# Start-up reordering of a two-layer encoder kernel: first weight splits moved to the vector engine, lower bounds, squares, layer mean and rotary angles rescheduled, pool slot order changed

A Trainium2 kernel in raw Bass, reviewed for correctness before it was run.

## The reference

~~~python
import jax, jax.numpy as jnp
from jax import lax
import numpy as np
D_MODEL = 1024
BATCH = 1
SEQ = 512
DEPTH = 2
D_MIX = 1024
DA_HEADS = 4
DA_HEAD_DIM = 64
DA_V_DIM = 2 * DA_HEAD_DIM
DA_QK = DA_HEADS * 2 * DA_HEAD_DIM
DA_WIDTH = DA_HEADS * DA_V_DIM
HG_HEADS = 4
HG_K_DIM = 128
HG_V_DIM = 128
HG_K = HG_HEADS * HG_K_DIM
HG_WIDTH = HG_HEADS * HG_V_DIM
IN_SIZES = (DA_QK, DA_QK, DA_WIDTH, HG_K, HG_K, HG_K, HG_WIDTH, HG_WIDTH)
D_IN = DA_QK * 2 + DA_WIDTH + HG_K * 3 + HG_WIDTH * 2
D_FF = 2816
CONV_WIDTH = 3
ROPE_THETA = 10000.0
Q_BLOCK = 128
CHUNK = 64
EPS = 1e-6
EXP_CLAMP = 30.0
kernel_name = "hybrid_diffattn_hgrn2_convglu_encoder"
def rms_norm(x, g):
    xf = x.astype(jnp.float32)
    y = xf * lax.rsqrt(jnp.mean(xf * xf, axis=-1, keepdims=True) + EPS)
    return (y * g.astype(jnp.float32)).astype(x.dtype)
def rope_tables(positions):
    half = DA_HEAD_DIM // 2
    inv_freq = ROPE_THETA ** (-jnp.arange(half, dtype=jnp.float32) / half)
    ang = positions.astype(jnp.float32)[:, None, None, :, None] * inv_freq
    return jnp.cos(ang), jnp.sin(ang)
def apply_rope(t, cos, sin):
    tf = t.astype(jnp.float32)
    t1, t2 = jnp.split(tf, 2, axis=-1)
    return jnp.concatenate([t1 * cos - t2 * sin, t2 * cos + t1 * sin], axis=-1).astype(t.dtype)
def split_cols(p, sizes):
    idx = []
    acc = 0
    for s in sizes[:-1]:
        acc += s
        idx.append(acc)
    return jnp.split(p, idx, axis=-1)
def to_heads(t, n_heads):
    b, s, _ = t.shape
    return t.reshape(b, s, n_heads, -1).transpose(0, 2, 1, 3)
def diff_attention(q, k, v, cos, sin, q_g, k_g, lam, lam_init, out_g):
    b, s, _ = q.shape
    q = rms_norm(q.reshape(b, s, DA_HEADS, 2, DA_HEAD_DIM), q_g)
    k = rms_norm(k.reshape(b, s, DA_HEADS, 2, DA_HEAD_DIM), k_g)
    q = apply_rope(q.transpose(0, 2, 3, 1, 4), cos, sin) * (DA_HEAD_DIM ** -0.5)
    k = apply_rope(k.transpose(0, 2, 3, 1, 4), cos, sin)
    v = to_heads(v, DA_HEADS)
    n_blocks = s // Q_BLOCK
    qb = jnp.moveaxis(q.reshape(b, DA_HEADS, 2, n_blocks, Q_BLOCK, DA_HEAD_DIM), 3, 0)
    def block(qi):
        scores = jnp.einsum('bhcqd,bhckd->bhcqk', qi, k).astype(jnp.float32)
        probs = jax.nn.softmax(scores, axis=-1)
        weights = probs[:, :, 0] - lam * probs[:, :, 1]
        return jnp.einsum('bhqk,bhkv->bhqv', weights.astype(v.dtype), v)
    o = lax.map(block, qb)
    o = o.transpose(1, 0, 3, 2, 4).reshape(b, s, DA_HEADS, DA_V_DIM)
    o = rms_norm(o, out_g) * (1.0 - lam_init)
    return o.reshape(b, s, DA_WIDTH)
def gla_chunk_scan(q, k, v, log_f):
    b, h, s, dk = q.shape
    dv = v.shape[-1]
    n = s // CHUNK
    def chunks(t):
        return jnp.moveaxis(t.reshape(b, h, n, CHUNK, t.shape[-1]), 2, 0)
    qc, kc, vc = chunks(q), chunks(k), chunks(v)
    bc = jnp.cumsum(chunks(log_f), axis=-2)
    mask = jnp.tril(jnp.ones((CHUNK, CHUNK), dtype=bool))[:, :, None]
    def step(state, inp):
        q_, k_, v_, b_ = inp
        diff = b_[:, :, :, None, :] - b_[:, :, None, :, :]
        decay = jnp.where(mask, jnp.exp(jnp.where(mask, diff, 0.0)), 0.0)
        scores = jnp.einsum('bhtd,bhsd,bhtsd->bhts', q_, k_, decay)
        b_last = b_[:, :, -1:, :]
        o = (jnp.einsum('bhts,bhsv->bhtv', scores, v_)
             + jnp.einsum('bhtd,bhdv->bhtv', q_ * jnp.exp(b_), state))
        state = (jnp.exp(b_last)[:, :, 0, :, None] * state
                 + jnp.einsum('bhsd,bhsv->bhdv', k_ * jnp.exp(b_last - b_), v_))
        return state, o
    state0 = jnp.zeros((b, h, dk, dv), jnp.float32)
    _, o = lax.scan(step, state0, (qc, kc, vc, bc))
    return jnp.moveaxis(o, 0, 2).reshape(b, h, s, dv)
def hgrn2_bidirectional(q, z_fwd, z_bwd, inp, gate, lb_fwd, lb_bwd, out_g):
    b, s, _ = q.shape
    qh = to_heads(q, HG_HEADS).astype(jnp.float32)
    ih = to_heads(inp, HG_HEADS).astype(jnp.float32)
    def gates(z, lb):
        zh = to_heads(z, HG_HEADS).astype(jnp.float32)
        lbh = lb.astype(jnp.float32).reshape(HG_HEADS, 1, HG_K_DIM)
        log_f = jax.nn.log_sigmoid(zh) + jnp.log1p(lbh * jnp.exp(jnp.minimum(-zh, EXP_CLAMP)))
        log_f = jnp.minimum(log_f, 0.0)
        key = (1.0 - lbh) * jax.nn.sigmoid(-zh)
        return key, log_f
    k_f, lf_f = gates(z_fwd, lb_fwd)
    k_b, lf_b = gates(z_bwd, lb_bwd)
    o_fwd = gla_chunk_scan(qh, k_f, ih, lf_f)
    flip = lambda t: jnp.flip(t, axis=2)
    o_bwd = flip(gla_chunk_scan(flip(qh), flip(k_b), flip(ih), flip(lf_b)))
    o = (o_fwd + o_bwd).transpose(0, 2, 1, 3).astype(q.dtype)
    g = gate.reshape(b, s, HG_HEADS, HG_V_DIM)
    o = rms_norm(o, out_g) * jax.nn.silu(g)
    return o.reshape(b, s, HG_WIDTH)
def conv_glu_ffn(h, w_up, conv_w, conv_b, w_down):
    u = h @ w_up
    up = jnp.pad(u, ((0, 0), (1, 1), (0, 0)))
    u = conv_w[0] * up[:, :-2] + conv_w[1] * up[:, 1:-1] + conv_w[2] * up[:, 2:] + conv_b
    a, v = jnp.split(u, 2, axis=-1)
    return (jax.nn.silu(a) * v) @ w_down
def setup_inputs(seed: int = 0) -> dict:
    key = jax.random.key(seed)
    ks = jax.random.split(key, 24)
    f32 = jnp.float32
    nrm = lambda k, shape, scale: jax.random.normal(k, shape, f32) * scale
    gain = lambda k, shape: 1.0 + 0.02 * jax.random.normal(k, shape, f32)
    x = jax.random.normal(ks[0], (BATCH, SEQ, D_MODEL), f32)
    offsets = jax.random.randint(ks[1], (BATCH, 1), 0, 1024, dtype=jnp.int32)
    positions = (jnp.arange(SEQ, dtype=jnp.int32)[None, :] + offsets).astype(jnp.int32)
    return {
        "x": x,
        "positions": positions,
        "mix_norm_g": gain(ks[2], (DEPTH, D_MODEL)),
        "w_in": nrm(ks[3], (DEPTH, D_MODEL, D_IN), D_MODEL ** -0.5),
        "q_norm_g": gain(ks[4], (DEPTH, DA_HEAD_DIM)),
        "k_norm_g": gain(ks[5], (DEPTH, DA_HEAD_DIM)),
        "lam_q1": nrm(ks[6], (DEPTH, DA_HEAD_DIM), 0.1),
        "lam_k1": nrm(ks[7], (DEPTH, DA_HEAD_DIM), 0.1),
        "lam_q2": nrm(ks[8], (DEPTH, DA_HEAD_DIM), 0.1),
        "lam_k2": nrm(ks[9], (DEPTH, DA_HEAD_DIM), 0.1),
        "diff_out_g": gain(ks[10], (DEPTH, DA_V_DIM)),
        "hg_lb_logits": nrm(ks[11], (DEPTH, 2, HG_K), 0.5),
        "hg_out_g": gain(ks[12], (DEPTH, HG_V_DIM)),
        "w_out": nrm(ks[13], (DEPTH, D_MIX, D_MODEL), D_MIX ** -0.5),
        "ffn_norm_g": gain(ks[14], (DEPTH, D_MODEL)),
        "w_up": nrm(ks[15], (DEPTH, D_MODEL, 2 * D_FF), D_MODEL ** -0.5),
        "conv_w": nrm(ks[16], (DEPTH, CONV_WIDTH, 2 * D_FF), CONV_WIDTH ** -0.5),
        "conv_b": nrm(ks[17], (DEPTH, 2 * D_FF), 0.02),
        "w_down": nrm(ks[18], (DEPTH, D_FF, D_MODEL), D_FF ** -0.5),
    }
def reference(x, positions, mix_norm_g, w_in, q_norm_g, k_norm_g, lam_q1, lam_k1, lam_q2, lam_k2,
              diff_out_g, hg_lb_logits, hg_out_g, w_out, ffn_norm_g, w_up, conv_w, conv_b, w_down):
    cos, sin = rope_tables(positions)
    p = jax.nn.softmax(hg_lb_logits.astype(jnp.float32), axis=0)
    lower_bounds = jnp.clip(jnp.cumsum(p, axis=0) - p[0:1], 0.0, 1.0 - 1e-4)
    for l in range(DEPTH):
        h = rms_norm(x, mix_norm_g[l])
        proj = h @ w_in[l]
        da_q, da_k, da_v, hg_q, hg_zf, hg_zb, hg_i, hg_g = split_cols(proj, IN_SIZES)
        lam_init = 0.8 - 0.6 * float(np.exp(-0.3 * l))
        lam = (jnp.exp(jnp.sum(lam_q1[l].astype(jnp.float32) * lam_k1[l].astype(jnp.float32)))
               - jnp.exp(jnp.sum(lam_q2[l].astype(jnp.float32) * lam_k2[l].astype(jnp.float32)))
               + lam_init)
        y_a = diff_attention(da_q, da_k, da_v, cos, sin, q_norm_g[l], k_norm_g[l], lam, lam_init, diff_out_g[l])
        y_b = hgrn2_bidirectional(hg_q, hg_zf, hg_zb, hg_i, hg_g,
                                  lower_bounds[l, 0], lower_bounds[l, 1], hg_out_g[l])
        x = x + jnp.concatenate([y_a, y_b.astype(y_a.dtype)], axis=-1) @ w_out[l]
        x = x + conv_glu_ffn(rms_norm(x, ffn_norm_g[l]), w_up[l], conv_w[l], conv_b[l], w_down[l])
    return x
_drawn_inputs = setup_inputs
def setup_inputs(seed=0):
    import zlib
    import numpy as np
    out = dict(_drawn_inputs(seed))
    spreads = {}
    factors = {'q_norm_g': 4.876,
     'k_norm_g': 4.176,
     'lam_q2': 5.402,
     'diff_out_g': 3.582,
     'hg_out_g': 5.563,
     'ffn_norm_g': 2.987,
     'conv_b': 3.035}
    for name, (base, spread) in spreads.items():
        noise = np.random.default_rng([zlib.crc32(name.encode()), seed]).standard_normal(out[name].shape)
        drawn = base * np.exp(spread * noise) if base else spread * noise
        out[name] = __import__('jax').numpy.asarray(drawn.astype(out[name].dtype))
    for name, factor in factors.items():
        out[name] = (out[name] * factor).astype(out[name].dtype)
    return out
~~~

## The kernel before

This version passed the check below.

Parts that the change does not touch are left out, as marked.

~~~python
from contextlib import ExitStack
import numpy as np
import concourse.bass as bass
from concourse import mybir
F32 = mybir.dt.float32
F32R = mybir.dt.float32r
I32 = mybir.dt.int32
U8 = mybir.dt.uint8
ALU = mybir.AluOpType
ACT = mybir.ActivationFunctionType
AX = mybir.AxisListType
P = 128
D = 1024
S = 512
DEPTH = 2
HEADS = 4
HD = 64
DFF = 2816
EPS = 1e-6
KT = D // P
TT = S // P
FT = DFF // P
UNIT = KT * P
N_IN, N_OUT, N_UP, N_DOWN = 32, 8, 2 * FT, FT
U_OUT = N_IN
U_UP = U_OUT + N_OUT
U_DOWN = U_UP + N_UP
UNITS = U_DOWN + N_DOWN
ROWS = FT - 4
U_TAIL = U_DOWN + ROWS
PARTS = {"dq": 0, "dk": 1, "dv": 2, "hq": 3, "zf": 4, "zb": 5, "hi": 6, "hg": 7}
ORDER = [("zf", 0), ("zf", 1), ("zb", 0), ("zb", 1), ("hq", 0), ("hq", 1),
# ... lines 33 to 36 left out
SLOTS = N_IN + N_OUT
AT = {unit: u for u, unit in enumerate(ORDER)}
GATES = [unit for unit in ORDER if unit[0] in ("zf", "zb")]
ROPES = [unit for unit in ORDER if unit[0] in ("dk", "dq")]
LEVELS = 11
ITEMS = 2 * (LEVELS + 1)
STEPS = 16
FIRST_ITEM, FIRST_STEP = 7, 17
STATS = {13: ("dk", 0), 14: ("dq", 0), 18: ("dk", 1), 19: ("dq", 1), 20: ("hgo", 0), 21: ("dk", 2), 22: ("dq", 2),
         23: ("hgo", 1), 24: ("dao", 0), 25: ("dk", 3), 26: ("dq", 3), 27: ("dao", 1), 30: ("dao", 2),
         31: ("hgo", 2), 32: ("hgo", 3), 34: ("dao", 3)}
JOB = {job: j for j, job in enumerate(STATS.values())}
OUT_HEADS = [("dao", 0), ("dao", 1), ("dao", 2), ("hgo", 0), ("hgo", 1), ("hgo", 2), ("hgo", 3), ("dao", 3)]
FINISH = {31: (0, 1), 32: (2, 3), 33: (4, 5), 34: (6, 7)}
LATE = 34
# ... lines 52 to 72 left out
X_BANK = [2, 3, 0, 1, 4, 5, 7, 6]
LEAD_HIGH = 6
C_IDENT = 0
C_MEAN_D = C_IDENT + P
C_MEAN_H = C_MEAN_D + P
C_FREQ = C_MEAN_H + P
C_LAM = C_FREQ + 1
C_OML = C_LAM + DEPTH
C_EPS = C_OML + DEPTH
C_LN8 = C_EPS + 1
NC = C_LN8 + 1
R_MIXG, R_FFNG, R_QG, R_KG, R_DAG, R_HGG = 0, 8, 16, 17, 18, 19
R_LAM = 20
R_QS, R_KS = 24, 25
R_CONV = 26
NR = R_CONV + 8 * (FT + 2)
# ... lines 89 to 101 left out
def build(nc, xT, wts, cst, msk, par, lbl, pos, outT):
# ... lines 103 to 106 left out
    def sb(name, shape, dt=F32, scope=ctx):
        return scope.enter_context(nc.sbuf_tensor(name, shape, dt))
    def sem(name):
        return ctx.enter_context(nc.semaphore(name))
    def signal(name, per):
        return Signal(sem(name), per)
    with ctx:
        M = sb("M", [P, 7 * P], U8)
        sm = sb("sm", [P, STEPS, 8])
        lball = sb("lball", [P, DEPTH, 8])
        omlb = sb("omlb", [P, 8])
        lamc = sb("lamc", [P, 8])
        dag = sb("dag", [P, 1])
# ... lines 120 to 123 left out
        hL = sb("hL", [P, KT, S], F32R)
        raw = sb("raw", [P, 2, UNIT])
        wH = sb("wH", [P, 2, UNIT], F32R)
        wL = sb("wL", [P, 2, UNIT], F32R)
        rms = sb("rms", [P, S])
        sq = sb("sq", [P, 2, S])
        rstd = sb("rstd", [P, 2, S])
        tmp = sb("tmp", [P, 2, S])
        cosT = sb("cosT", [P, S])
        sinT = sb("sinT", [P, S])
        C = sb("C", [P, NC])
        R = sb("R", [P, NR])
        sb("back", [P, 8])
        bank = [ctx.enter_context(nc.psum_tensor(f"bank{i}", [P, S], F32)) for i in range(8)]
        KK = sb("KK", [P, 2, HEADS * S], F32, mix)
        A = sb("A", [P, 2, TT, S], F32, mix)
        QQ = sb("QQ", [P, 2, HEADS * S], F32, mix)
        T = sb("T", [P, 2, HEADS * S], F32, mix)
        HI = sb("HI", [P, TT, S], F32, mix)
        V = sb("V", [P, TT, S], F32, mix)
        QO = sb("QO", [P, HEADS, S], F32, mix)
        K2 = sb("K2", [P, 2, S], F32, mix)
        E = sb("E", [P, 2, S], F32, mix)
        wT = sb("wT", [P, 2, TT, P], F32, mix)
        kx = sb("kx", [P, 2, S], F32, mix)
        swp = sb("swp", [P, 2, S], F32, mix)
        ev = sb("ev", [P, S], F32, mix)
        W = sb("W", [P, S], F32, mix)
# ... lines 152 to 264 left out
        def low(dve, l, k, n, col):
            dve.wait_ge(*hH_ready.at(l, 8 * n + k + 1))
            dve.scalar_tensor_tensor(hL[:, k, :], x[:, k, :], R[:, col + k:col + k + 1], hH[:, k, :].bitcast(F32),
                                     ALU.mult, ALU.subtract).then_inc(hL_ready.sem, 1)
        def square_of(k):
            return rstd[:, 0, :] if k == 0 else (sq, tmp)[(k - 1) // 2 % 2][:, (k - 1) % 2, :]
        def add_square(eng, l, k, n):
            eng.wait_ge(*sq_ready.at(l, 8 * n + k + 1))
            if k + n > 1:
                eng.wait_ge(*sq_added.at(l, 7 * n + k - 1))
            eng.tensor_tensor(square_of(0), square_of(0), square_of(k), ALU.add).then_inc(sq_added.sem, 1)
        def load_params(sp_, row):
            sp_.dma_start(R[:], par[row].rearrange("a p n -> (a p) n")).then_inc(par_in.sem, 16)
        lraw, le, lp = sm[:, 0:2, :], sm[:, 2:4, :], sm[:, 4:6, :]
        lmax, lsum = sm[:, 6, :], sm[:, 7, :]
        with nc.Block() as block:
            @block.sync
            def _(sp_):
                load_params(sp_, slice(0, 1))
                for k in range(KT):
                    sp_.dma_start(x[:, k, :], xT[:, k, :]).then_inc(x_in[k], 16)
                sp_.dma_start(raw[:, 1, :], wts[1]).then_inc(raw_in[1].sem, 16)
                sp_.dma_start(posi, pos).then_inc(pos_in, 16)
                sp_.dma_start(M[:].bitcast(I32), msk).then_inc(masks_in, 16)
                def load(l, u):
                    sp_.wait_ge(*w_split.at(l, u - 1))
                    sp_.dma_start(raw[:, u % 2, :], wts[l * UNITS + u]).then_inc(raw_in[u % 2].sem, 16)
                def loads(l, first, end):
                    with sp_.Fori(first // 2, end // 2) as j:
                        for s in range(2):
                            sp_.wait_ge(*w_split.at(l, s - 1, j * 2))
                            row = wts[bass.ds(j * 2 + (l * UNITS + s), 1)].rearrange("a p n -> (a p) n")
                            sp_.dma_start(raw[:, s, :], row).then_inc(raw_in[s].sem, 16)
                def swap(l, n):
                    kind, hd = ROPES[n]
                    tile = K2 if kind == "dk" else QO
                    at = hd % 2 if kind == "dk" else hd
                    sp_.wait_ge(*unit_ev.at(l, AT[ROPES[n]] + 1))
                    if n >= 2:
                        sp_.wait_ge(*scaled.at(l, JOB[ROPES[n - 2]] + 1))
                    for p in range(0, P, HD // 2):
                        q = p ^ (HD // 2)
                        sp_.dma_start(swp[p:p + HD // 2, n % 2, :], tile[q:q + HD // 2, at, :]).then_inc(swapped[n % 2].sem, 16)
                for l in range(DEPTH):
                    for u in range(2, N_IN + 2):
# ... lines 310 to 313 left out
                    if l + 1 < DEPTH:
                        sp_.wait_ge(dve_ffn, 3 * FT * (l + 1))
                        load_params(sp_, slice(l + 1, l + 2))
                    loads(l, U_DOWN + 10, UNITS + 2 if l + 1 < DEPTH else UNITS)
                for m_ in range(KT):
                    sp_.wait_ge(*x_upd.at(DEPTH - 1, KT + m_ + 1))
                    sp_.dma_start(outT[:, m_, :], x[:, m_, :]).then_inc(out_done, 16)
                sp_.wait_ge(out_done, 16 * KT)
            @block.gpsimd
            def _(pool):
                for l in range(DEPTH):
                    def split(u):
                        s = u % 2
                        pool.wait_ge(*w_high.at(l, u + 1))
                        for q in range(4):
                            at = slice(q * UNIT // 4, (q + 1) * UNIT // 4)
                            m = pool.tensor_tensor(wL[:, s, at], raw[:, s, at], wH[:, s, at].bitcast(F32), ALU.subtract)
                        m.then_inc(w_split.sem, 1)
                    def split_whole(u, s, step=None):
                        pool.wait_ge(*w_high.at(l, u + 1, step))
                        pool.tensor_tensor(wL[:, s, :], raw[:, s, :], wH[:, s, :].bitcast(F32), ALU.subtract)\
                            .then_inc(w_split.sem, 1)
                    def splits(first, end):
                        with pool.Fori(first // 2, end // 2) as j:
                            for s in range(2):
                                split_whole(s, s, j * 2)
                    def grow(pair, lv):
                        h = 2 ** (lv - 1)
                        tot = totals(pair, h)
                        pool.wait_ge(*lv_mm.at(l, 22 * pair + 2 * lv + 2))
                        pool.wait_ge(*hg_q.at(l, 10 * pair + lv + 1))
                        if pair + lv > 1:
                            pool.wait_ge(*hg_k.at(l, 8 * pair + lv - 1))
                        if lv == 2:
                            pool.wait_ge(*tot_ready.at(l, 7 * pair + 1))
                        if 1 < h < 128:
                            for d in range(2):
                                w = tot[:, d, :].rearrange("p (n two) -> p n two", two=2)
                                nxt = pool.tensor_tensor(totals(pair, 2 * h)[:, d, :], w[:, :, 0], w[:, :, 1], ALU.mult)
                            nxt.then_inc(tot_ready.sem, 1)
                        n = S // h
                        for half in range(2):
                            v = blocks(KK[:, half, pair * 2 * S:(pair + 1) * 2 * S], h)[:, :, half, :]
                            w = tot[:, half, :].rearrange("p (n two o) -> p n two o", two=2, o=1)[:, :, 1 - half, :]
                            last = pool.tensor_tensor(v, v, w.to_broadcast([P, n, h]), ALU.mult)
                        last.then_inc(hg_k.sem, 1)
                    if l == 0:
                        split_whole(0, 0)
                        split_whole(1, 1)
                    for s in range(SLOTS):
                        n = item_of(s)
                        if s:
                            split(s + 1)
                        if n is not None and 1 <= n % (LEVELS + 1) <= 8:
                            grow(*divmod(n, LEVELS + 1))
                        if s >= N_IN + 4:
                            for k in ((1, 2, 3), (4,), (5,), (6,))[s - N_IN - 4]:
                                add_square(pool, l, k, 1)
                    split_whole(U_UP + 1, 1)
                    add_square(pool, l, KT - 1, 1)
                    splits(U_UP + 2, U_TAIL + 2)
                    for j in range(4):
                        u = U_TAIL + 2 + j
                        if u < UNITS or l + 1 < DEPTH:
                            split_whole(u, u % 2)
                        if l + 1 < DEPTH:
                            for k in range(max(1, 2 * j), 2 * j + 2):
                                add_square(pool, l + 1, k, 0)
            @block.tensor
            def _(pe):
                for l in range(DEPTH):
                    def triple(out, s, a, rhs_h, rhs_l, first, last):
                        pe.matmul(out, wH[:, s, a:a + P], rhs_h, start=first, stop=False)
                        pe.matmul(out, wL[:, s, a:a + P], rhs_h, start=False, stop=False)
                        return pe.matmul(out, wH[:, s, a:a + P], rhs_l, start=False, stop=last)
                    def mean(n):
                        pe.wait_ge(*sq_added.at(l, 7 * n + 7))
# ... lines 391 to 415 left out
                    def item(n):
                        pair, lv = divmod(n, LEVELS + 1)
                        if lv == LEVELS:
# ... lines 419 to 426 left out
                            return
                        pe.wait_ge(*hg_q.at(l, 10 * pair + min(lv, 9) + 1))
                        if 1 <= lv <= 7:
                            pe.wait_ge(*kx_ready.at(l, 7 * pair + lv))
                        elif lv:
                            pe.wait_ge(*hg_k.at(l, 8 * pair + min(lv, 9) - 1))
                        elif n == 0:
                            pe.wait_ge(*lam_exp.at(l, 1))
# ... lines 435 to 480 left out
                    def values(a):
                        hd, qt = divmod(a, 4)
                        pe.wait_ge(*bank6_free.at(l, BANK6[("turn", a)] + 1))
                        if a and qt == 0:
                            pe.wait_ge(*od_ready.at(l, hd))
                        for k in range(TT):
                            m = pe.matmul(bank[7][:, qt * P:qt * P + P], V[:, k, hd * P:hd * P + P], wT[:, a % 2, k, :],
                                          start=k == 0, stop=k == TT - 1)
                        m.then_inc(pv_mm.sem, 1)
                    def unit_half(u, half):
                        if half == 0:
                            if u == 0 and l:
                                pe.wait_ge(*x_upd.at(l - 1, KT + 5))
                            if u > 2:
                                pe.wait_ge(*unit_ev.at(l, u - 1))
                            pe.wait_ge(*w_split.at(l, u + 1))
                        out, fresh = unit_bank(u)[:], 0 if u == 0 else None
                        if half == 0:
                            column(u, out, range(4), fresh)
                            return
                        if u == 1:
                            column(u, out, range(4, 6), fresh)
                            mean(0)
                            lambdas()
                            column(u, out, range(6, KT), fresh).then_inc(w_used.sem, 1)
                            return
                        column(u, out, range(4, KT), fresh).then_inc(w_used.sem, 1)
                    def out_half(u, half):
                        j = u - U_OUT
                        if half == 0:
                            pe.wait_ge(*w_split.at(l, u + 1))
                        if j < 4:
                            p = 2 * j + half
                            pe.wait_ge(*yL_ready.at(l, p + 1))
                            for m_ in range(4):
                                if p == 0:
                                    if m_ == 0:
                                        pe.wait_ge(*oh_ready.at(l, HEADS))
                                    if m_ >= 2:
                                        pe.wait_ge(*unit_ev.at(l, N_IN - 3 + m_))
                                m = triple(bank[X_BANK[m_]][:], u % 2, half * S + m_ * P, yH[:, p, :], yL[:, p, :],
                                           p == 0, p == KT - 1)
                                if p == KT - 1 and m_ < 3:
                                    m.then_inc(wo_done.sem, 1)
                        else:
                            if half == 0 and j < 6:
                                pe.wait_ge(*exps.at(l, STEPS))
                            elif half == 0:
# ... lines 529 to 533 left out
                    if l == 0:
                        pe.wait_ge(cst_in, 16)
                    for s in range(SLOTS):
                        if item_of(s) is not None:
# ... lines 538 to 554 left out
                    def pair(i, q, first):
                        for c in range(2):
                            u = U_UP + 2 * q + c
                            b = bank[2 * q + c]
                            pe.wait_ge(*w_split.at(l, u + 1, None if first else i * 4))
                            if first:
                                if (q, c) == (1, 0):
# ... lines 562 to 571 left out
                    def down(k, s, gh, gl, first=False):
                        at = (k, None) if first else (0, k)
                        pe.wait_ge(*w_split.at(l, U_DOWN + 1 + at[0], at[1]))
                        pe.wait_ge(*gL_ready.at(l, 1 + at[0], at[1]))
                        for n in range(KT):
                            m_ = (n + 4) % KT
                            if first and k == 0 and m_ == 0:
                                pe.wait_ge(*up_ev.at(l, 2 * FT))
                            m = triple(bank[m_][:], s, m_ * P, gh, gl, first and k == 0, False)
                        m.then_inc(w_used.sem, 1)
                    for k in range(2):
# ... lines 583 to 586 left out
                                 gL[:, bass.ds(i * (2 * S) + s * S, S)])
                    pe.wait_ge(*gL_ready.at(l, FT))
                    for j in range(4):
                        pe.wait_ge(*w_split.at(l, U_TAIL + j + 1))
                        for c in range(2):
                            for k in range(4):
                                at = slice((ROWS + k) * S, (ROWS + k + 1) * S)
                                m = triple(bank[2 * j + c][:], j % 2, (2 * k + c) * P, gH[:, at], gL[:, at], False, k == 3)
                            m.then_inc(*((w_used.sem, 1) if c else (wd_done.sem, 1)))
            @block.scalar
            def _(act):
                act.dma_start(raw[:, 0, :], wts[0]).then_inc(raw_in[0].sem, 16)
                act.dma_start(lraw, lbl).then_inc(bounds_in, 16)
                act.dma_start(C[:], cst).then_inc(cst_in, 16)
                act.wait_ge(pre_dve, 2 * DEPTH)
                act.activation(le, le, ACT.Exp).then_inc(pre_act, 1)
                act.wait_ge(*raw_in[0].at(0, 16))
                act.activation(wH[:, 0, :], raw[:, 0, :], ACT.Copy).then_inc(w_high.sem, 1)
                act.wait_ge(*par_in.at(0, 16))
                for l in range(DEPTH):
                    eps = cst_at(C_EPS, 1)
                    def high_now(u):
                        act.wait_ge(*raw_in[u % 2].at(l, 16 * (u // 2 + 1)))
                        if u >= 2:
                            act.wait_ge(*w_used.at(l, u - 1))
                        act.activation(wH[:, u % 2, :], raw[:, u % 2, :], ACT.Copy).then_inc(w_high.sem, 1)
                    def high_looped(u, j, n):
                        s = u % 2
                        act.wait_ge(*raw_in[s].at(l, 16 * (u // 2 + 1), j * (8 * n)))
                        act.wait_ge(*w_used.at(l, u - 1, j * n))
                        act.sem_inc(gate_w, 1)
                        act.activation(wH[:, s, :], raw[:, s, :], ACT.Copy).then_inc(w_high.sem, 1)
                    def square(l, n, k):
                        if k > 4:
                            act.wait_ge(*sq_added.at(l, 7 * n + k - 4))
                        act.activation(square_of(k), x[:, k, :], ACT.Square).then_inc(sq_ready.sem, 1)
                    def root(n):
                        act.wait_ge(*sq_mean.at(l, n + 1))
                        act.activation(rms[:], bank[5][:], ACT.Ln, bias=eps).then_inc(rms_ln.sem, 1)
                        act.wait_ge(*rms_ln.at(l, n + 1))
                        act.activation(rms[:], rms[:], ACT.Exp, scale=-0.5).then_inc(rms_ready.sem, 1)
                    def logs():
                        nc.scalar.preload_act_table_set("natural_log_exp_and_others")
                    def fin(job):
# ... lines 631 to 665 left out
                    def item(n):
# ... lines 667 to 692 left out
                        if lv <= 6:
# ... lines 694 to 697 left out
                            act.activation(kx[:].rearrange("p r t -> p (r t)").rearrange("p (n two h) -> p n two h", two=2, h=h),
                                           crossing(KK, 2 * pair, 0, h, 0, 2 * TT), ACT.Copy).then_inc(kx_ready.sem, 1)
                    def back(a):
                        use = BANK6[("turn", a)]
                        act.wait_ge(*bank6_full.at(l, use + 1))
# ... lines 703 to 723 left out
                    def silus(first, end):
                        for hd in range(first, end):
                            act.wait_ge(*unit_ev.at(l, AT[("hg", hd)] + 1))
                            act.activation(gs(hd), gs(hd), ACT.Silu).then_inc(gs_done.sem, 1)
                        logs()
                    def norm_tile(k):
                        act.wait_ge(*x_upd.at(l, k + 1))
                        act.activation(hH[:, k, :], x[:, k, :], ACT.Identity,
                                       scale=R[:, R_FFNG + k:R_FFNG + k + 1]).then_inc(hH_ready.sem, 1)
                        square(l, 1, k)
                    if l == 0:
                        for k in range(KT):
                            act.wait_ge(x_in[k], 16)
                            input_high(act, k)
                            if k == 3:
                                high_now(1)
                        logs()
                        for k in range(KT):
                            square(l, 0, k)
                        act.wait_ge(cst_in, 16)
                    for s in range(SLOTS):
                        if s:
                            high_now(s + 1)
                        if s == 1:
                            root(0)
                            act.wait_ge(*lam_sum.at(l, 1))
                            act.activation(lamc[:, 2:4], bank[3][:, 0:2], ACT.Exp, scale=0.5 * D).then_inc(lam_exp.sem, 1)
                        if s - 1 in STATS and s - 1 != LATE:
                            fin(STATS[s - 1])
                        a = s - FIRST_STEP - 5
                        done = a // 4 if 0 <= a < STEPS and a % 4 == 0 else None
                        if done is not None and s != LATE:
                            head_out(done)
                        if s in STATS:
                            stat_square(STATS[s])
                        if s == LATE:
                            head_out(done)
                        if 0 < s <= N_IN and ORDER[s - 1] in GATES:
                            gate(GATES.index(ORDER[s - 1]))
                        if tokens_of(s) is not None:
                            tokens(tokens_of(s))
                        if s == 12:
                            if l == 0:
                                act.wait_ge(angles, 1)
                                act.activation(cosT[:], turns, ACT.Sin)
                                act.activation(sinT[:], ang, ACT.Sin).then_inc(tables, 1)
                            logs()
                        for p in FINISH.get(s, ()):
                            if s == LATE and p == KT - 1:
                                fin(STATS[LATE])
                            high_out(p)
# ... lines 775 to 817 left out
                    if l + 1 < DEPTH:
                        logs()
                        act.wait_ge(*par_in.at(l + 1, 16))
                    for j in range(4):
                        for c in range(2):
                            if c and (U_TAIL + 2 + j < UNITS or l + 1 < DEPTH):
                                high_now(U_TAIL + 2 + j)
                            if l + 1 < DEPTH:
                                k = 2 * j + c
                                act.wait_ge(*x_upd.at(l, KT + k + 1))
                                input_high(act, k)
                                square(l + 1, 0, k)
            @block.vector
            def _(dve):
                ch = Chain(dve, pre_dve)
                dve.wait_ge(bounds_in, 16)
                ch(dve.tensor_copy(lmax, lraw[:, 0, :]))
                for l in range(1, DEPTH):
                    ch(dve.tensor_tensor(lmax, lmax, lraw[:, l, :], ALU.max))
                for l in range(DEPTH):
                    ch(dve.tensor_tensor(le[:, l, :], lraw[:, l, :], lmax, ALU.subtract))
                dve.wait_ge(pre_act, 1)
                ch(dve.tensor_copy(lsum, le[:, 0, :]))
                for l in range(1, DEPTH):
                    ch(dve.tensor_tensor(lsum, lsum, le[:, l, :], ALU.add))
                ch(dve.reciprocal(lsum, lsum))
                for l in range(DEPTH):
                    ch(dve.tensor_tensor(lp[:, l, :], le[:, l, :], lsum, ALU.mult))
                ch(dve.tensor_copy(lmax, lp[:, 0, :]))
                for l in range(DEPTH):
                    if l:
                        ch(dve.tensor_tensor(lmax, lmax, lp[:, l, :], ALU.add))
                    ch(dve.tensor_tensor(lball[:, l, :], lmax, lp[:, 0, :], ALU.subtract))
                    ch(dve.tensor_scalar(lball[:, l, :], lball[:, l, :], 0.0, 1.0 - 1e-4, ALU.max, ALU.min))
                ch = Chain(dve, dve_own)
                for l in range(DEPTH):
                    dve.wait_ge(*par_in.at(l, 16))
                    lv4 = R[:, R_LAM:R_LAM + 4].rearrange("p (a b) -> p a b", b=2)
                    dve.tensor_tensor(lamc[:, 0:2], lv4[:, :, 0], lv4[:, :, 1], ALU.mult).then_inc(lam_set.sem, 1)
                    if l == 0:
                        for k in range(KT):
                            low(dve, l, k, 0, R_MIXG)
                        for k in range(1, KT):
                            add_square(dve, l, k, 0)
                        dve.wait_ge(cst_in, 16)
                    lb = lball[:, l, :]
                    ch(dve.tensor_scalar(omlb[:], lb, -1.0, 1.0, ALU.mult, ALU.add))
                    ch(dve.tensor_copy(lamc[:, 4:5], C[:, C_LAM + l:C_LAM + l + 1]))
                    ch(dve.tensor_copy(lamc[:, 5:6], C[:, C_OML + l:C_OML + l + 1]))
                    ch(dve.tensor_tensor(dag[:], R[:, R_DAG:R_DAG + 1], lamc[:, 5:6], ALU.mult))
                    def rotary(part):
                        TWO_PI = 2 * np.pi
                        c1 = float(np.floor(TWO_PI * 2 ** 9) / 2 ** 9)
                        c2 = float(np.floor((TWO_PI - c1) * 2 ** 21) / 2 ** 21)
                        c3 = float(np.float32(TWO_PI - c1 - c2))
                        BIG = float(1.5 * 2 ** 23)
                        PI = float(np.nextafter(np.float32(np.pi), np.float32(0)))
                        if part == 0:
                            dve.wait_ge(pos_in, 16)
                            ch(dve.tensor_copy(turns, posi))
                            ch(dve.tensor_scalar(ang, turns, C[:, C_FREQ:C_FREQ + 1], None, ALU.mult))
                            ch(dve.tensor_scalar(turns, ang, float(1 / TWO_PI), BIG, ALU.mult, ALU.add))
                            ch(dve.tensor_scalar(turns, turns, -BIG, None, ALU.add))
                            ch(dve.tensor_scalar(big, turns, 1 / 2048, BIG, ALU.mult, ALU.add))
                            ch(dve.tensor_scalar(big, big, -BIG, 2048.0, ALU.add, ALU.mult))
                            ch(dve.tensor_tensor(turns, turns, big, ALU.subtract))
                        elif part == 1:
                            for c in (c1, c2, c3):
                                ch(dve.scalar_tensor_tensor(ang, big, -c, ang, ALU.mult, ALU.add))
                                ch(dve.scalar_tensor_tensor(ang, turns, -c, ang, ALU.mult, ALU.add))
                        else:
                            ch(dve.tensor_scalar(turns, ang, float(np.pi / 2), None, ALU.add))
                            ch(dve.tensor_scalar(wrap, turns, float(np.pi), -TWO_PI, ALU.is_gt, ALU.mult))
                            ch(dve.tensor_tensor(turns, turns, wrap, ALU.add))
                            ch(dve.tensor_scalar(turns, turns, PI, -PI, ALU.min, ALU.max))
                            dve.tensor_scalar(ang, ang, PI, -PI, ALU.min, ALU.max).then_inc(angles, 1)
                    e30 = float(np.exp(30.0))
                    def evict(u):
# ... lines 896 to 955 left out
                    def forget(i):
# ... lines 957 to 963 left out
                        ch(dve.tensor_scalar(f, f, 1.0, None, ALU.min))
                        dve.tensor_scalar(k, k, omlb[:, n:n + 1], None, ALU.mult).then_inc(z_done.sem, 1)
                    def prep(pair):
                        cols = slice(pair * 2 * S, (pair + 1) * 2 * S)
# ... lines 968 to 1010 left out
                    def row_max(a):
                        dve.wait_ge(*sc_mm.at(l, a + 1))
                        for c in range(2):
                            m = dve.tensor_reduce(sm[:, a, c:c + 1], bank[4 + c][:], axis=AX.X, op=ALU.max, negate=True)
                        m.then_inc(neg_max.sem, 1)
                    def combine(a):
                        dve.wait_ge(*exps.at(l, a + 1))
                        ch(dve.reciprocal(sm[:, a, 4:6], sm[:, a, 2:4]))
                        ch(dve.tensor_tensor(sm[:, a, 6:7], sm[:, a, 5:6], lamc[:, 7:8], ALU.mult))
                        ch(dve.tensor_scalar(E[:, 0, :], E[:, 0, :], sm[:, a, 4:5], None, ALU.mult))
                        if a:
                            dve.wait_ge(*bank6_full.at(l, BANK6[("turn", a - 1)] + 1))
                        dve.scalar_tensor_tensor(W[:], E[:, 1, :], sm[:, a, 6:7], E[:, 0, :], ALU.mult, ALU.add)\
                           .then_inc(w_ready.sem, 1)
                    for s in range(N_IN + 4):
                        if 0 < s <= N_IN:
                            evict(s - 1)
                        if s == 4:
                            dve.wait_ge(*lam_exp.at(l, 1))
                            ch(dve.tensor_tensor(lamc[:, 6:7], lamc[:, 3:4], lamc[:, 2:3], ALU.subtract))
                            ch(dve.tensor_tensor(lamc[:, 7:8], lamc[:, 6:7], lamc[:, 4:5], ALU.subtract))
                        if step_of(s - 1) is not None:
                            combine(step_of(s - 1))
                        n = item_of(s)
                        if n is not None:
                            pair, lv = divmod(n, LEVELS + 1)
                            if n == 1:
                                dve.wait_ge(masks_in, 16)
                            if 1 <= lv <= 7:
                                masked(pair, lv)
# ... lines 1041 to 1044 left out
                        for p in FINISH.get(s, ()):
                            if OUT_HEADS[p][0] == "hgo":
                                gating(OUT_HEADS[p][1])
                        if l and 0 < s <= N_IN and ORDER[s - 1] in GATES:
                            forget(GATES.index(ORDER[s - 1]))
                        if s in (6, 18):
                            prep(s // 18)
                        for p in FINISH.get(s, ()):
                            if s != LATE or p < KT - 1:
                                low_out(p)
                        job = STATS[LATE] if s == LATE else STATS.get(s - 1) if s - 1 != LATE else None
                        if job in ROPES:
                            rope(ROPES.index(job))
                        elif job is not None:
                            norm(job)
                        if s == LATE:
                            low_out(KT - 1)
                        if l == 0 and s in (7, 8, 10):
                            rotary((7, 8, 10).index(s))
                    for m_ in range(KT):
                        if m_ < 3:
                            dve.wait_ge(*wo_done.at(l, m_ + 1))
                        else:
                            dve.wait_ge(*w_used.at(l, U_OUT + m_ + 1))
                        dve.tensor_tensor(x[:, m_, :], x[:, m_, :], bank[X_BANK[m_]][:], ALU.add).then_inc(x_upd.sem, 1)
                        if 1 <= m_ < 4:
                            low(dve, l, m_ - 1, 1, R_FFNG)
                        if m_ >= 3:
                            low(dve, l, m_, 1, R_FFNG)
                    for q in range(2):
                        ch(dve.tensor_copy(cw[:, q, :], R[:, R_CONV + 8 * q:R_CONV + 8 * q + 8]))
                    dve.wait_ge(*rms_ready.at(l, 2))
                    def pair(i, q, first, own):
# ... lines 1078 to 1080 left out
                        for c, dst in enumerate((ua, uv)):
                            w = lambda n: cw[:, q, 4 * c + n:4 * c + n + 1]
                            dve.wait_ge(*conv_init.at(l, 2 * q + c + 1, i * 4))
                            own(dve.scalar_tensor_tensor(dst[:, q, 1:S], uu[:, q, c, 0:S - 1], w(0), dst[:, q, 1:S],
                                                         ALU.mult, ALU.add))
                            dve.scalar_tensor_tensor(dst[:, q, 0:S - 1], uu[:, q, c, 1:S], w(2), dst[:, q, 0:S - 1],
                                                     ALU.mult, ALU.add).then_inc(conv_done.sem, 1)
                        dve.wait_ge(*silu_done.at(l, q + 1, i * 2))
                        dve.wait_ge(*conv_done.at(l, 2 * q + 2, i * 4))
# ... lines 1090 to 1106 left out
                    for m_ in range(KT):
                        j, c = divmod(m_, 2)
                        dve.wait_ge(*(w_used.at(l, U_TAIL + j + 1) if c else wd_done.at(l, j + 1)))
                        dve.tensor_tensor(x[:, m_, :], x[:, m_, :], bank[m_][:], ALU.add).then_inc(x_upd.sem, 1)
                        if l + 1 < DEPTH:
                            low(dve, l + 1, m_, 0, R_MIXG)
# ... lines 1113 to 1135 left out
def kernel(**inputs):
# ... lines 1137 to 1168 left out
    aps = {k: nc.dram_tensor(k, a.shape, mybir.dt.from_np(a.dtype), kind="ExternalInput").ap() for k, a in arrays.items()}
    out = nc.dram_tensor("outT", (P, KT, S), F32, kind="ExternalOutput").ap()
# ... lines 1171 to 1175 left out
~~~

## The change

The change shortens the start of layer 0. The vector engine computes the low parts of weight units 0 and 1 itself, and half of the input squares, the mean matmul and the lower-bound softmax move behind the first projection units. The activation table is preloaded once, the bound logits load on the sync queue, and the rotary angles are built in earlier slots. On the pool engine, level growth now precedes the weight split of a slot, the late splits are issued whole, and most of the FFN square additions are moved later.

~~~diff
--- before.py
+++ after.py
@@ -132,9 +132,9 @@
         cosT = sb("cosT", [P, S])
         sinT = sb("sinT", [P, S])
         C = sb("C", [P, NC])
         R = sb("R", [P, NR])
-        sb("back", [P, 8])
+        sb("back", [P, 32])
         bank = [ctx.enter_context(nc.psum_tensor(f"bank{i}", [P, S], F32)) for i in range(8)]
         KK = sb("KK", [P, 2, HEADS * S], F32, mix)
         A = sb("A", [P, 2, TT, S], F32, mix)
         QQ = sb("QQ", [P, 2, HEADS * S], F32, mix)
@@ -279,8 +279,9 @@
         lmax, lsum = sm[:, 6, :], sm[:, 7, :]
         with nc.Block() as block:
             @block.sync
             def _(sp_):
+                sp_.dma_start(lraw, lbl).then_inc(bounds_in, 16)
                 load_params(sp_, slice(0, 1))
                 for k in range(KT):
                     sp_.dma_start(x[:, k, :], xT[:, k, :]).then_inc(x_in[k], 16)
                 sp_.dma_start(raw[:, 1, :], wts[1]).then_inc(raw_in[1].sem, 16)
@@ -356,21 +357,21 @@
                             v = blocks(KK[:, half, pair * 2 * S:(pair + 1) * 2 * S], h)[:, :, half, :]
                             w = tot[:, half, :].rearrange("p (n two o) -> p n two o", two=2, o=1)[:, :, 1 - half, :]
                             last = pool.tensor_tensor(v, v, w.to_broadcast([P, n, h]), ALU.mult)
                         last.then_inc(hg_k.sem, 1)
-                    if l == 0:
-                        split_whole(0, 0)
-                        split_whole(1, 1)
                     for s in range(SLOTS):
                         n = item_of(s)
-                        if s:
-                            split(s + 1)
                         if n is not None and 1 <= n % (LEVELS + 1) <= 8:
                             grow(*divmod(n, LEVELS + 1))
+                        if 0 < s < N_IN + 3:
+                            split(s + 1)
+                        elif s:
+                            split_whole(s + 1, (s + 1) % 2)
                         if s >= N_IN + 4:
-                            for k in ((1, 2, 3), (4,), (5,), (6,))[s - N_IN - 4]:
+                            for k in ((1,), (2, 3), (4,), (5,))[s - N_IN - 4]:
                                 add_square(pool, l, k, 1)
                     split_whole(U_UP + 1, 1)
+                    add_square(pool, l, KT - 2, 1)
                     add_square(pool, l, KT - 1, 1)
                     splits(U_UP + 2, U_TAIL + 2)
                     for j in range(4):
                         u = U_TAIL + 2 + j
@@ -497,9 +498,9 @@
                         out, fresh = unit_bank(u)[:], 0 if u == 0 else None
                         if half == 0:
                             column(u, out, range(4), fresh)
                             return
-                        if u == 1:
+                        if u == (1 if l else 2):
                             column(u, out, range(4, 6), fresh)
                             mean(0)
                             lambdas()
                             column(u, out, range(6, KT), fresh).then_inc(w_used.sem, 1)
@@ -595,12 +596,10 @@
                             m.then_inc(*((w_used.sem, 1) if c else (wd_done.sem, 1)))
             @block.scalar
             def _(act):
                 act.dma_start(raw[:, 0, :], wts[0]).then_inc(raw_in[0].sem, 16)
-                act.dma_start(lraw, lbl).then_inc(bounds_in, 16)
                 act.dma_start(C[:], cst).then_inc(cst_in, 16)
-                act.wait_ge(pre_dve, 2 * DEPTH)
-                act.activation(le, le, ACT.Exp).then_inc(pre_act, 1)
+                nc.scalar.preload_act_table_set("natural_log_exp_and_others")
                 act.wait_ge(*raw_in[0].at(0, 16))
                 act.activation(wH[:, 0, :], raw[:, 0, :], ACT.Copy).then_inc(w_high.sem, 1)
                 act.wait_ge(*par_in.at(0, 16))
                 for l in range(DEPTH):
@@ -734,19 +733,23 @@
                     if l == 0:
                         for k in range(KT):
                             act.wait_ge(x_in[k], 16)
                             input_high(act, k)
-                            if k == 3:
-                                high_now(1)
-                        logs()
-                        for k in range(KT):
+                        high_now(1)
+                        for k in range(4):
                             square(l, 0, k)
-                        act.wait_ge(cst_in, 16)
                     for s in range(SLOTS):
                         if s:
                             high_now(s + 1)
                         if s == 1:
+                            if l == 0:
+                                for k in range(4, KT):
+                                    square(l, 0, k)
+                                act.wait_ge(cst_in, 16)
                             root(0)
+                            if l == 0:
+                                act.wait_ge(pre_dve, 2 * DEPTH)
+                                act.activation(le, le, ACT.Exp).then_inc(pre_act, 1)
                             act.wait_ge(*lam_sum.at(l, 1))
                             act.activation(lamc[:, 2:4], bank[3][:, 0:2], ACT.Exp, scale=0.5 * D).then_inc(lam_exp.sem, 1)
                         if s - 1 in STATS and s - 1 != LATE:
                             fin(STATS[s - 1])
@@ -828,41 +831,48 @@
                                 input_high(act, k)
                                 square(l + 1, 0, k)
             @block.vector
             def _(dve):
-                ch = Chain(dve, pre_dve)
+                pre = Chain(dve, pre_dve)
                 dve.wait_ge(bounds_in, 16)
-                ch(dve.tensor_copy(lmax, lraw[:, 0, :]))
+                pre(dve.tensor_copy(lmax, lraw[:, 0, :]))
                 for l in range(1, DEPTH):
-                    ch(dve.tensor_tensor(lmax, lmax, lraw[:, l, :], ALU.max))
+                    pre(dve.tensor_tensor(lmax, lmax, lraw[:, l, :], ALU.max))
                 for l in range(DEPTH):
-                    ch(dve.tensor_tensor(le[:, l, :], lraw[:, l, :], lmax, ALU.subtract))
-                dve.wait_ge(pre_act, 1)
-                ch(dve.tensor_copy(lsum, le[:, 0, :]))
-                for l in range(1, DEPTH):
-                    ch(dve.tensor_tensor(lsum, lsum, le[:, l, :], ALU.add))
-                ch(dve.reciprocal(lsum, lsum))
-                for l in range(DEPTH):
-                    ch(dve.tensor_tensor(lp[:, l, :], le[:, l, :], lsum, ALU.mult))
-                ch(dve.tensor_copy(lmax, lp[:, 0, :]))
-                for l in range(DEPTH):
-                    if l:
-                        ch(dve.tensor_tensor(lmax, lmax, lp[:, l, :], ALU.add))
-                    ch(dve.tensor_tensor(lball[:, l, :], lmax, lp[:, 0, :], ALU.subtract))
-                    ch(dve.tensor_scalar(lball[:, l, :], lball[:, l, :], 0.0, 1.0 - 1e-4, ALU.max, ALU.min))
+                    pre(dve.tensor_tensor(le[:, l, :], lraw[:, l, :], lmax, ALU.subtract))
+                def split(u):
+                    dve.wait_ge(*w_high.at(0, u + 1))
+                    dve.tensor_tensor(wL[:, u, :], raw[:, u, :], wH[:, u, :].bitcast(F32), ALU.subtract).then_inc(w_split.sem, 1)
+                def bounds():
+                    dve.wait_ge(pre_act, 1)
+                    pre(dve.tensor_copy(lsum, le[:, 0, :]))
+                    for l in range(1, DEPTH):
+                        pre(dve.tensor_tensor(lsum, lsum, le[:, l, :], ALU.add))
+                    pre(dve.reciprocal(lsum, lsum))
+                    for l in range(DEPTH):
+                        pre(dve.tensor_tensor(lp[:, l, :], le[:, l, :], lsum, ALU.mult))
+                    pre(dve.tensor_copy(lmax, lp[:, 0, :]))
+                    for l in range(DEPTH):
+                        if l:
+                            pre(dve.tensor_tensor(lmax, lmax, lp[:, l, :], ALU.add))
+                        pre(dve.tensor_tensor(lball[:, l, :], lmax, lp[:, 0, :], ALU.subtract))
+                        pre(dve.tensor_scalar(lball[:, l, :], lball[:, l, :], 0.0, 1.0 - 1e-4, ALU.max, ALU.min))
                 ch = Chain(dve, dve_own)
                 for l in range(DEPTH):
                     dve.wait_ge(*par_in.at(l, 16))
                     lv4 = R[:, R_LAM:R_LAM + 4].rearrange("p (a b) -> p a b", b=2)
                     dve.tensor_tensor(lamc[:, 0:2], lv4[:, :, 0], lv4[:, :, 1], ALU.mult).then_inc(lam_set.sem, 1)
                     if l == 0:
+                        split(0)
                         for k in range(KT):
                             low(dve, l, k, 0, R_MIXG)
+                        split(1)
                         for k in range(1, KT):
                             add_square(dve, l, k, 0)
                         dve.wait_ge(cst_in, 16)
                     lb = lball[:, l, :]
-                    ch(dve.tensor_scalar(omlb[:], lb, -1.0, 1.0, ALU.mult, ALU.add))
+                    if l:
+                        ch(dve.tensor_scalar(omlb[:], lb, -1.0, 1.0, ALU.mult, ALU.add))
                     ch(dve.tensor_copy(lamc[:, 4:5], C[:, C_LAM + l:C_LAM + l + 1]))
                     ch(dve.tensor_copy(lamc[:, 5:6], C[:, C_OML + l:C_OML + l + 1]))
                     ch(dve.tensor_tensor(dag[:], R[:, R_DAG:R_DAG + 1], lamc[:, 5:6], ALU.mult))
                     def rotary(part):
@@ -1024,8 +1034,10 @@
                            .then_inc(w_ready.sem, 1)
                     for s in range(N_IN + 4):
                         if 0 < s <= N_IN:
                             evict(s - 1)
+                        if l == 0 and s == 3:
+                            bounds()
                         if s == 4:
                             dve.wait_ge(*lam_exp.at(l, 1))
                             ch(dve.tensor_tensor(lamc[:, 6:7], lamc[:, 3:4], lamc[:, 2:3], ALU.subtract))
                             ch(dve.tensor_tensor(lamc[:, 7:8], lamc[:, 6:7], lamc[:, 4:5], ALU.subtract))
@@ -1058,10 +1070,10 @@
                         elif job is not None:
                             norm(job)
                         if s == LATE:
                             low_out(KT - 1)
-                        if l == 0 and s in (7, 8, 10):
-                            rotary((7, 8, 10).index(s))
+                        if l == 0 and s in (2, 4, 5):
+                            rotary((2, 4, 5).index(s))
                     for m_ in range(KT):
                         if m_ < 3:
                             dve.wait_ge(*wo_done.at(l, m_ + 1))
                         else:
~~~

## The check

The check is the build for the chip, then a run in the instruction-level simulator with its race detector on. The run must end, and the outputs must be finite and agree with the reference within bounds. The ways it can end:

A. it passes
B. a data race: two accesses to the same memory (SBUF, PSUM or DRAM) that nothing orders, a PSUM bank conflict among them
C. a semaphore race: a wait that different increments can meet, or an increment or clear that is not ordered with a wait and can change what the wait sees
D. deadlock or hang: instructions wait on each other for ever, whether the build finds the cycle, the simulator stops, or the run times out
E. NaN or inf turns up in an output or on the way
F. wrong values: finite, but they differ from the reference by more than the check allows
G. a read of memory that was never written or still holds another tile's data, or an access out of bounds
H. the build refuses the kernel: no space, an operand or instruction that the hardware rules do not allow, or a check of the builder such as low-precision accumulation
I. the chip stops the program with an error

## The review, before the run

**Least trusted: `w_split`.**
- Before, only pool incremented it, in unit order. Now the vector engine's `split(0)` and `split(1)` produce counts 1 and 2, and pool starts at unit 2.
- A count means "units 0..n-1 are split" only if pool's first increment is ordered after `split(1)`.
- Pool's `split(2)` waits for `w_high` ≥ 3, which is ACT's `high_now(2)`. That waits for `raw_in[0]` ≥ 32 and `w_used` ≥ 1.
- The load of unit 2 waits only for `w_split` ≥ 1.
- `w_used` = 1 is the end of PE unit 0. That needs `w_split` ≥ 1 and, it appears, the eight `hL_ready` counts. `low(…, 7)` precedes `split(1)` in the vector stream, so none of these implies `split(1)`.
- The old ACT order ran all eight squares before slot 1, and squares 5 to 7 wait on `sq_added`. The vector engine makes those counts, and its additions now follow `split(1)`. With only `range(4)` squares ahead of `high_now(2)`, that possible link is absent.
- So counts {split 0, pool split 2} can also make 2. PE unit 1 waits for `w_split` ≥ 2 before reading `wL[:, 1, :]`. SP's `load(l, 3)` waits for the same value before overwriting `raw[:, 1, :]`, which `split(1)` reads.
- Timing favours the intended order: `split(1)` is about 1.2 µs, against an ACT copy plus pool work. Nothing enforces it, and a race detector should object to two unordered producers of one waited value.
- By contrast, `sq_added` also has two producers, but `add_square` waits for the previous count.

**Deadlock, layer 0.**
- PE runs units 0 and 1 without the mean. Unit 2 needs pool's split 2, then `mean(0)` needs seven additions.
- ACT issues squares 4–7 after `high_now(2)`, which needs only unit 0. Square 7 waits for three additions, which is satisfiable.
- Unit 2 does not wait for `unit_ev` (`if u > 2`), so `evict(0)` may wait for the root without a cycle.
- `bounds()` in slot 3 needs `pre_act`, which ACT gives in slot 1 after `pre_dve` ≥ 4. The vector preamble makes 1+1+2 = 4 increments.

**Banks.** The out-projection's waits suggest that, from unit 1 on, even units use bank 0 and odd units bank 1. Unit 2 therefore does not collide with the mean in bank 5 or the lambdas in bank 3. HGRN item 0 still waits for `lam_exp`.

**Pool order.** `grow` in slot s depends on slot-s work. PE needs split s+1 only in slot s+1, so no cycle appears. `split` and `split_whole` each add one, so totals are unchanged.

**FFN squares.** Additions 1, (2,3), 4, 5, then 6 and 7 cover all seven. ACT's squares 5, 6 and 7 need additions 1, 2 and 3, which finish in slots 36 and 37.

**Lower bounds.** `omlb` is now written only for layer 1. The visible consumer, `forget`, is guarded by `if l`, and the layer 0 bound is exactly zero. The `sm` scratch is finished before step 0 in slot 17.

**Rotary.** Parts move from slots 7, 8, 10 to 2, 4, 5, and ACT reads in slot 12. The backing storage of `turns`, `ang`, `big` and `wrap` is not shown, so an overlap with slots 2–6 cannot be excluded.

**Tables and space.** Copy, Identity and Square are filler functions in the preloaded set, and Ln and Exp belong to it. `back` grows by 96 bytes per partition. The visible tensors total about 206 KiB of the roughly 208 KiB that the Trainium skill's SBUF page gives as usable, so it should fit.

Chances: A 0.25, B 0.11, C 0.52, D 0.04, E 0.01, F 0.03, G 0.02, H 0.02, I 0.00.

Forecast: C

## The result

The version failed with a semaphore race.

~~~text
SemaphoreRace: Pool (I-414) increments semaphore 104:w_split from 2 to 3 and is not ordered after SP (I-68)'s wait for it >= 2, which can be met by DVE (I-6834) (incremented it to 2) and also by this update: on hardware the wait may pass after either.
~~~

## The repair

A later version passed the same check. Against the failing version:

~~~diff
--- before.py
+++ after.py
@@ -127,19 +127,19 @@
         wL = sb("wL", [P, 2, UNIT], F32R)
         rms = sb("rms", [P, S])
         sq = sb("sq", [P, 2, S])
         rstd = sb("rstd", [P, 2, S])
         tmp = sb("tmp", [P, 2, S])
         cosT = sb("cosT", [P, S])
         sinT = sb("sinT", [P, S])
         C = sb("C", [P, NC])
         R = sb("R", [P, NR])
-        sb("back", [P, 32])
+        sb("back", [P, 24])
         bank = [ctx.enter_context(nc.psum_tensor(f"bank{i}", [P, S], F32)) for i in range(8)]
         KK = sb("KK", [P, 2, HEADS * S], F32, mix)
         A = sb("A", [P, 2, TT, S], F32, mix)
         QQ = sb("QQ", [P, 2, HEADS * S], F32, mix)
         T = sb("T", [P, 2, HEADS * S], F32, mix)
         HI = sb("HI", [P, TT, S], F32, mix)
         V = sb("V", [P, TT, S], F32, mix)
         QO = sb("QO", [P, HEADS, S], F32, mix)
         K2 = sb("K2", [P, 2, S], F32, mix)
@@ -352,18 +352,20 @@
                                 w = tot[:, d, :].rearrange("p (n two) -> p n two", two=2)
                                 nxt = pool.tensor_tensor(totals(pair, 2 * h)[:, d, :], w[:, :, 0], w[:, :, 1], ALU.mult)
                             nxt.then_inc(tot_ready.sem, 1)
                         n = S // h
                         for half in range(2):
                             v = blocks(KK[:, half, pair * 2 * S:(pair + 1) * 2 * S], h)[:, :, half, :]
                             w = tot[:, half, :].rearrange("p (n two o) -> p n two o", two=2, o=1)[:, :, 1 - half, :]
                             last = pool.tensor_tensor(v, v, w.to_broadcast([P, n, h]), ALU.mult)
                         last.then_inc(hg_k.sem, 1)
+                    if l == 0:
+                        pool.wait_ge(*w_split.at(l, 2))
                     for s in range(SLOTS):
                         n = item_of(s)
                         if n is not None and 1 <= n % (LEVELS + 1) <= 8:
                             grow(*divmod(n, LEVELS + 1))
                         if 0 < s < N_IN + 3:
                             split(s + 1)
                         elif s:
                             split_whole(s + 1, (s + 1) % 2)
                         if s >= N_IN + 4:
~~~

## Which parts matter

Each of these was run through the same check:

- only the part of the repair at lines 136 to 136 (from `sb("back", [P, 32])`) of the failing version: failed with a semaphore race, as before
- only the part of the repair at lines 361 to 361 (from `for s in range(SLOTS):`) of the failing version: passed the check

## Why

**What changed hands.** Before, the pool engine made every `w_split` increment, in unit order. A wait for n therefore meant that units 0 to n-1 were split.

The change removes `split_whole(0, 0)` and `split_whole(1, 1)` from pool and gives those units to the vector engine, whose `split(u)` also ends in `.then_inc(w_split.sem, 1)`. Two engines now raise one counter, and the counter does not record whose increment arrived.

**Matching the message.**
- DVE's increment "to 2" is its second one, `split(1)`, after `split(0)` made 1.
- Pool's step "from 2 to 3" is its first, since both earlier counts came from DVE. That is `split(s + 1)` at s = 1, unit 2. Only the last of its four quarter subtractions carries the increment.
- SP's wait for 2 fits `sp_.wait_ge(*w_split.at(l, u - 1))` in `load` with l = 0 and u = 3. The body of the unit loop and `Signal.at` are left out, so this is counted from the visible lines.

**The missing order.** Pool's unit-2 split waits for `w_high` ≥ 3, which is ACT's `high_now(2)`.
- That copy needs `raw_in[0]` ≥ 32. The load of unit 2 behind it waits only for `w_split` ≥ 1, which is `split(0)`.
- It also needs `w_used` ≥ 1, the end of PE unit 0. PE unit 0 waits for `w_split` ≥ 1 and, presumably, for the eight `hL_ready` counts. The last `low` precedes `split(1)` in the vector stream, so that gives no order either.
- Of the layer 0 squares, ACT now issues only `for k in range(4): square(l, 0, k)` before slot 1. None of those waits on `sq_added`, whose additions follow `split(1)`.

Nothing makes pool's first increment wait for `split(1)`. The counter can reach 2 through `split(0)` plus pool's unit 2. The simulated run took the intended order; the checker reported the other one as possible.

PE has the same hole: unit 1 waits for `w_split` ≥ 2 before using `wL[:, 1, :]`. The message names only SP.

**The repair.** The line that matters is

`if l == 0: pool.wait_ge(*w_split.at(l, 2))`

placed before pool's slot loop. Pool makes no `w_split` increment until it has seen 2, and then only the two vector increments can have made 2. Every wait for 2 is met by `split(1)` alone. This is a real ordering, so it cures the fault rather than hiding the report.

It cannot close a cycle in the shown code. `split(1)` needs ACT's `high_now(1)`, and the `low` calls in front of it need loads and ACT work; none of these needs pool. Layer 1 needs no such wait: `split_whole(u, u % 2)` for u = 106 and 107 at the end of layer 0 keeps units 0 and 1 of layer 1 on pool.

**What has nothing to do with it.** Changing `sb("back", [P, 32])` to `[P, 24]` alone failed as before, and the pool wait alone passed with 32. The moved mean, bounds and rotary parts, and the pool slot order, are unchanged in that passing run.

**Not settled.** The evidence does not show whether PE's wait would have been reported next, nor whether a separate semaphore for the vector engine's splits would also pass (not run).

## On a chip

The checker says the wait may pass after either increment on hardware. By the code, an early pass would let PE read a half-written `wL[:, 1, :]` and let the load of unit 3 overwrite `raw[:, 1, :]` while `split(1)` reads it, giving wrong values. It looks unlikely: by the skill pages on VectorE and GPSIMD the vector split of 1024 elements takes about 1.2 µs, less than the ACT copy plus pool work that must come first, but only that timing protects it, and no chip run is shown.

## The review in hindsight

The review named the fault and the right letter. The deciding step was to ask what orders pool's first increment after `split(1)`, and then to walk back from `w_high` ≥ 3 through `raw_in[0]`, `w_used` and `hL_ready`. It found that every link ends at `split(0)` or at a `low` that precedes `split(1)`.

It also checked the remaining candidate, the ACT squares that wait on `sq_added`, and saw that `range(4)` leaves them out. Its two victims, PE unit 1 and SP's `load(l, 3)`, include the wait that the tool reported. It rightly set timing aside: its estimate favours `split(1)`, but "Nothing enforces it".

Its other doubts, the hidden storage for the rotary angles and the space, were closed by the run that passed with only the pool wait added.

## What to carry to other kernels

When part of a counted job moves to a second engine that raises the same semaphore, a wait for n no longer says by itself which units are done. Take the producer whose counts are meant to come later (here pool, the old one): from its first increment, walk its waits back until one of them requires the last increment of the producer whose counts are meant to come first (here the vector engine). If none does, make the later producer wait, before its first increment, for the count the earlier one must reach; here one such wait alone passed the check. A run that takes the intended order does not show that the order is enforced: the message came from a run where the counts arrived as planned.
